# Earlier next-norm transposes in the FFN's closing down-projection, and a split of the conv layer-norm scaling around the last retention head's outputs

A Trainium2 kernel in raw Bass, reviewed for correctness before it was run.

## The reference

~~~python
import jax, jax.numpy as jnp
from jax import lax
import numpy as np
D_MODEL = 1024
BATCH = 1
SEQ = 256
DEPTH = 2
PLE_DIM = 256
D_FF = ((8 * D_MODEL // 3 + 127) // 128) * 128
CONV_CH = D_MODEL
CONV_K = 31
RET_HEADS = 4
RET_QK_DIM = D_MODEL // RET_HEADS
RET_V_DIM = 2 * D_MODEL // RET_HEADS
RET_QK = RET_HEADS * RET_QK_DIM
RET_V = RET_HEADS * RET_V_DIM
CHUNK = 128
ROPE_BASE = 10000.0
EPS = 1e-6
IN_W = 2 * CONV_CH + 2 * RET_QK + 2 * RET_V + 2 * D_MODEL
kernel_name = "hybrid_conformer_conv_retention_gated_macaron"
def rms_norm(t, g):
    tf = t.astype(jnp.float32)
    y = tf * lax.rsqrt(jnp.mean(tf * tf, axis=-1, keepdims=True) + EPS)
    return (y * g.astype(jnp.float32)).astype(t.dtype)
def layer_norm(t, g, b):
    tf = t.astype(jnp.float32)
    mu = jnp.mean(tf, axis=-1, keepdims=True)
    var = jnp.mean(jnp.square(tf - mu), axis=-1, keepdims=True)
    y = (tf - mu) * lax.rsqrt(var + EPS)
    return (y * g.astype(jnp.float32) + b.astype(jnp.float32)).astype(t.dtype)
def swiglu(t, w_gate, w_up, w_down):
    return (jax.nn.silu(t @ w_gate) * (t @ w_up)) @ w_down
def rotary(t, positions):
    half = t.shape[-1] // 2
    inv = ROPE_BASE ** (-jnp.arange(half, dtype=jnp.float32) / half)
    ang = positions.astype(jnp.float32)[..., None] * inv
    cos = jnp.cos(ang)[:, :, None, :]
    sin = jnp.sin(ang)[:, :, None, :]
    t1 = t[..., :half].astype(jnp.float32)
    t2 = t[..., half:].astype(jnp.float32)
    return jnp.concatenate([t1 * cos - t2 * sin, t2 * cos + t1 * sin], axis=-1).astype(t.dtype)
def conv_module(a, w_dw, b_dw, ln_g, ln_b, w_o):
    glu = a[..., :CONV_CH] * jax.nn.sigmoid(a[..., CONV_CH:])
    y = lax.conv_general_dilated(
        glu, w_dw[:, None, :].astype(glu.dtype), window_strides=(1,),
        padding=[(CONV_K - 1, 0)], dimension_numbers=("NWC", "WIO", "NWC"),
        feature_group_count=CONV_CH) + b_dw
    y = layer_norm(y, ln_g, ln_b)
    return jax.nn.silu(y) @ w_o
def retention(q, k, v):
    B, S, H, dk = q.shape
    dv = v.shape[-1]
    n = S // CHUNK
    log_g = jnp.log1p(-jnp.exp2(-5.0 - jnp.arange(H, dtype=jnp.float32)))
    idx = jnp.arange(CHUNK, dtype=jnp.float32)
    rel = idx[:, None] - idx[None, :]
    intra = jnp.where(rel >= 0, jnp.exp(log_g[:, None, None] * jnp.maximum(rel, 0.0)), 0.0)
    q_dec = jnp.exp(log_g[:, None] * (idx + 1.0))
    k_dec = jnp.exp(log_g[:, None] * (CHUNK - 1.0 - idx))
    chunk_dec = jnp.exp(log_g * CHUNK)
    def to_chunks(t):
        return t.astype(jnp.float32).reshape(B, n, CHUNK, H, t.shape[-1]).transpose(1, 0, 3, 2, 4)
    qc = to_chunks(q)
    kc = to_chunks(k) * (dk ** -0.5)
    vc = to_chunks(v)
    def step(state, qkv):
        qb, kb, vb = qkv
        scores = jnp.einsum("bhid,bhjd->bhij", qb, kb) * intra
        inner = jnp.einsum("bhij,bhje->bhie", scores, vb)
        cross = jnp.einsum("bhid,bhde->bhie", qb * q_dec[..., None], state)
        state = chunk_dec[:, None, None] * state + jnp.einsum(
            "bhjd,bhje->bhde", kb * k_dec[..., None], vb)
        return state, inner + cross
    s0 = jnp.zeros((B, H, dk, dv), jnp.float32)
    _, out = lax.scan(step, s0, (qc, kc, vc))
    return out.transpose(1, 0, 3, 2, 4).reshape(B, S, H, dv)
def setup_inputs(seed: int = 0) -> dict:
    key = jax.random.key(seed)
    ks = iter(jax.random.split(key, 40))
    def w(shape, fan_in):
        return jax.random.normal(next(ks), shape, jnp.float32) * (fan_in ** -0.5)
    def gain(shape):
        return 1.0 + 0.02 * jax.random.normal(next(ks), shape, jnp.float32)
    def small(shape):
        return 0.02 * jax.random.normal(next(ks), shape, jnp.float32)
    x = jax.random.normal(next(ks), (BATCH, SEQ, D_MODEL), jnp.float32)
    p = jax.random.normal(next(ks), (DEPTH, BATCH, SEQ, PLE_DIM), jnp.float32)
    offset = jax.random.randint(next(ks), (BATCH, 1), 0, 1024, dtype=jnp.int32)
    positions = offset + jnp.arange(SEQ, dtype=jnp.int32)[None, :]
    return {
        "x": x, "p": p, "positions": positions,
        "ffn1_norm": gain((DEPTH, D_MODEL)),
        "ffn1_w_gate": w((DEPTH, D_MODEL, D_FF), D_MODEL),
        "ffn1_w_up": w((DEPTH, D_MODEL, D_FF), D_MODEL),
        "ffn1_w_down": w((DEPTH, D_FF, D_MODEL), D_FF),
        "mix_norm": gain((DEPTH, D_MODEL)),
        "w_in": w((DEPTH, D_MODEL, IN_W), D_MODEL),
        "b_gates": small((DEPTH, 2, D_MODEL)),
        "conv_w": w((DEPTH, CONV_K, CONV_CH), CONV_K),
        "conv_b": small((DEPTH, CONV_CH)),
        "conv_ln_g": gain((DEPTH, CONV_CH)),
        "conv_ln_b": small((DEPTH, CONV_CH)),
        "w_conv_o": w((DEPTH, CONV_CH, D_MODEL), CONV_CH),
        "w_ret_o": w((DEPTH, RET_V, D_MODEL), RET_V),
        "w_out": w((DEPTH, D_MODEL, D_MODEL), D_MODEL),
        "ffn2_norm": gain((DEPTH, D_MODEL)),
        "ffn2_w_gate": w((DEPTH, D_MODEL, D_FF), D_MODEL),
        "ffn2_w_up": w((DEPTH, D_MODEL, D_FF), D_MODEL),
        "ffn2_w_down": w((DEPTH, D_FF, D_MODEL), D_FF),
        "ple_norm": gain((DEPTH, D_MODEL)),
        "w_ple_gate": w((DEPTH, D_MODEL, D_MODEL), D_MODEL),
        "w_ple_proj": w((DEPTH, PLE_DIM, D_MODEL), PLE_DIM),
        "ple_proj_norm": gain((DEPTH, D_MODEL)),
        "final_norm": gain((D_MODEL,)),
    }
def reference(x, p, positions, ffn1_norm, ffn1_w_gate, ffn1_w_up, ffn1_w_down,
              mix_norm, w_in, b_gates, conv_w, conv_b, conv_ln_g, conv_ln_b,
              w_conv_o, w_ret_o, w_out, ffn2_norm, ffn2_w_gate, ffn2_w_up, ffn2_w_down,
              ple_norm, w_ple_gate, w_ple_proj, ple_proj_norm, final_norm):
    B, S, _ = x.shape
    split_idx = np.cumsum([2 * CONV_CH, RET_QK, RET_QK, RET_V, RET_V, D_MODEL]).tolist()
    h = x
    for i in range(DEPTH):
        h = h + 0.5 * swiglu(rms_norm(h, ffn1_norm[i]), ffn1_w_gate[i], ffn1_w_up[i], ffn1_w_down[i])
        u = rms_norm(h, mix_norm[i])
        z = u @ w_in[i]
        a_conv, q, k, v, g_ret, z_ga, z_gb = jnp.split(z, split_idx, axis=-1)
        y_a = conv_module(a_conv, conv_w[i], conv_b[i], conv_ln_g[i], conv_ln_b[i], w_conv_o[i])
        qh = rotary(q.reshape(B, S, RET_HEADS, RET_QK_DIM), positions)
        kh = rotary(k.reshape(B, S, RET_HEADS, RET_QK_DIM), positions)
        o = retention(qh, kh, v.reshape(B, S, RET_HEADS, RET_V_DIM))
        o = o * lax.rsqrt(jnp.mean(o * o, axis=-1, keepdims=True) + EPS)
        o = (jax.nn.silu(g_ret.astype(jnp.float32)) * o.reshape(B, S, RET_V)).astype(h.dtype)
        y_b = o @ w_ret_o[i]
        m = jax.nn.sigmoid(z_ga + b_gates[i, 0]) * y_a + jax.nn.sigmoid(z_gb + b_gates[i, 1]) * y_b
        h = h + m @ w_out[i]
        h = h + 0.5 * swiglu(rms_norm(h, ffn2_norm[i]), ffn2_w_gate[i], ffn2_w_up[i], ffn2_w_down[i])
        e = rms_norm(p[i].astype(h.dtype) @ w_ple_proj[i], ple_proj_norm[i])
        gate = jax.nn.sigmoid(rms_norm(h, ple_norm[i]) @ w_ple_gate[i])
        h = h + gate * e
    return rms_norm(h, final_norm)
_drawn_inputs = setup_inputs
def setup_inputs(seed=0):
    import zlib
    import numpy as np
    out = dict(_drawn_inputs(seed))
    spreads = {}
    factors = {'ffn1_norm': 4.964,
     'mix_norm': 9.121,
     'b_gates': 8.0,
     'conv_b': 8.697,
     'conv_ln_g': 32.758,
     'conv_ln_b': 32.885,
     'ffn2_norm': 6.117,
     'ple_norm': 64.0,
     'ple_proj_norm': 39.648,
     'final_norm': 7.866}
    for name, (base, spread) in spreads.items():
        noise = np.random.default_rng([zlib.crc32(name.encode()), seed]).standard_normal(out[name].shape)
        drawn = base * np.exp(spread * noise) if base else spread * noise
        out[name] = __import__('jax').numpy.asarray(drawn.astype(out[name].dtype))
    for name, factor in factors.items():
        out[name] = (out[name] * factor).astype(out[name].dtype)
    return out
~~~

## The kernel before

This version passed the check below.

Parts that the change does not touch are left out, as marked.

~~~python
from contextlib import ExitStack
import numpy as np
import concourse.bass as bass
from concourse import mybir
ALU = mybir.AluOpType
ACT = mybir.ActivationFunctionType
F32 = mybir.dt.float32
F32R = mybir.dt.float32r
I32 = mybir.dt.int32
P = 128
DEPTH = 2
D = 1024
SEQ = 256
TB = SEQ // P
KT = D // P
D_FF = ((8 * D // 3 + 127) // 128) * 128
PLE = 256
CONV_K = 31
HEADS = 4
DK = D // HEADS
DV = 2 * D // HEADS
EPS = 1e-6
ROPE_BASE = 10000.0
HALF = DK // 2
COLS = 512
CHUNK = 2048
SLOTS = 3
FFN_UNITS = D_FF // 256
FFN1 = 0
FFN_CHUNKS = 3 * FFN_UNITS
WIN = FFN1 + FFN_CHUNKS
WIN_UNITS = 20
RET = WIN + 2 * WIN_UNITS + 1
CONVO = RET + 2 * HEADS + 1
OUT = CONVO + 4
FFN2 = OUT + 5
PLEP = FFN2 + 1
PG = FFN2 + FFN_CHUNKS
LAYER = PG + 4
EMPTY = (RET - 1, CONVO - 1)
CHUNKS = LAYER - len(EMPTY)
assert LAYER % SLOTS == 0
U_CONV, U_GATE, U_QK, U_V, U_G = 0, 4, 8, 12, 16
V_FFN1, V_MIX, V_FFN2, V_PLE, V_CONVB, V_LNG, V_LNB, V_TAPS = 0, 1, 2, 3, 4, 5, 6, 7
NVEC = 7 + CONV_K
N_FFN1, N_MIX, N_FFN2, N_PLE = range(4)
NORM_PIECES = 4 * 4
M_FFN1 = 0
M_GLU = M_FFN1 + FFN_UNITS
M_FFN2 = M_GLU + U_GATE - U_CONV
MIDS = M_FFN2 + FFN_UNITS
UNIT_ACTS = TB * (WIN_UNITS - U_QK)
MAGIC = 12582912.0
TWO_PI = 6.283185307179586
# ... lines 55 to 57 left out
PI_IN = 3.1415925
ROPE_STEPS = 17
POOL_STEPS = 14
POOL_SPLITS = tuple(WIN + n for n in (11, 13, 15, 17, 29, 31, 33, 35, 37, 39))
CONV_UNIT = 5
# ... lines 63 to 77 left out
def build_kernel(nc, stream, x, p, positions, vectors, b_gates, ple_gain, final_gain,
                 decay, inv_freq, identity, mean_matrix, out):
    ctx = ExitStack()
    with ctx:
        def sem(name):
            return ctx.enter_context(nc.semaphore(name))
# ... lines 84 to 113 left out
        PAD = CONV_K - 1
        gluT, o_gluT = at("gluT", [P, KT, PAD + SEQ])
        oT_hi, _ = at("oT_hi", [P, 4, SEQ], F32R, offset=o_gluT)
        oT_lo, _ = at("oT_lo", [P, 4, SEQ], F32R, offset=o_gluT + 4096)
        yT, o_yT = at("yT", [P, KT, SEQ])
        p_in, _ = at("p_in", [P, TB, PLE], offset=o_yT)
        hT_hi, _ = at("hT_hi", [P, 4, SEQ], F32R)
# ... lines 121 to 140 left out
        assert top[0] <= nc.sbuf_usable_end, top[0]
        channel_std, channel_mean = acted[:, 0, :], acted[:, 1, :]
        ssq = small[:, 0:4].rearrange("p (t n) -> p t n", t=TB)
        ms = small[:, 4:6]
# ... lines 145 to 156 left out
        ps = ctx.enter_context(nc.psum_tensor("ps", [P, 8, COLS], F32))
# ... lines 158 to 190 left out
        ln_rstd = sem("ln_rstd")
        normed = sem("normed")
        ln_silu = sem("ln_silu")
        ln_hi = sem("ln_hi")
# ... lines 195 to 266 left out
        def _(pe):
# ... lines 268 to 271 left out
                    rows = slice(i * COLS, (i + 1) * COLS) if col is None else slice(i * D + col, i * D + col + COLS)
                    for a, b in ((lhs_hi, w_hi), (lhs_hi, w_lo), (lhs_lo, w_hi)):
                        steps.append((a[:, kt, toks(t)], b[:, s, rows]))
                for n, (a, b) in enumerate(steps):
                    mm = pe.matmul(ps[:, bank, :], a, b, start=first and n == 0, stop=last and n == len(steps) - 1)
                return mm
            def half_unit(c, layer, banks, lhs_hi, lhs_lo, second, j=0, before=(), between=()):
                pe.wait_ge(lo_done[slot(c)], nth(c, layer, j) + 2)
                kts = range(4, 8) if second else range(4)
                for t in range(TB):
                    if before:
                        pe.wait_ge(before[0], before[1] + t)
                    mm = product(banks[t], lhs_hi, lhs_lo, kts, t, c, not second, second)
                    if t == 1:
                        mm.then_inc(used[slot(c)], 1)
                    elif second:
                        mm.then_inc(tb0_done, 1)
                    if t == 0:
                        for do in between:
                            do()
            def first_unit(c, layer, banks, lhs_hi, lhs_lo, ready, pieces, rest):
                half_unit(c, layer, banks, lhs_hi, lhs_lo, False, before=(ready, pieces + 1), between=(rest,))
                half_unit(c + 1, layer, banks, lhs_hi, lhs_lo, True, before=(ready, pieces + 3))
            def rows_chunk(c, layer, lhs, kts, first, last, j=0, after=None, before=None):
                pe.wait_ge(lo_done[slot(c)], nth(c, layer, j) + 2)
                for i in range(4):
                    n, t = half_of(i)
                    if before and i in before:
                        pe.wait_ge(*before[i])
                    mm = product(i, *lhs, kts, t, c, first, last, col=n * COLS)
                    if i == 3:
                        mm.then_inc(used[slot(c)], 1)
                    elif last:
                        mm.then_inc(piece_done, 1)
                    if after and i in after:
                        after[i]()
            def transpose4(bank, pieces):
                for n, a in enumerate(pieces):
                    mm = pe.transpose(ps[:, bank, n * P:(n + 1) * P], a, ident[:, :])
                return mm
            def norm_transposes(layer, q, pieces=range(4)):
                for i in pieces:
                    n, t = half_of(i)
                    pe.wait_ge(h_ready, layer * NORM_PIECES + q * 4 + i + 1)
                    if i >= 2:
                        pe.wait_ge(norm_g, layer * NORM_PIECES + q * 4 + i - 1)
                    transpose4(T0 + i % 2, [h[:, t, n * COLS + k * P:n * COLS + (k + 1) * P] for k in range(4)]
                               ).then_inc(norm_T, 1)
            def mid_transposes(layer, n):
                pe.wait_ge(mid_ready, layer * 2 * MIDS + 2 * n + 2)
                transpose4(T0, [mid[:, t, k * P:(k + 1) * P] for k in range(2) for t in range(TB)]
                           ).then_inc(mid_T, 1)
            def ffn(layer, F, q, mids, next_q):
                hT = (hT_hi, hT_lo)
                def down(c, j, kts=range(2), first=False, last=False, unit=0, after=None):
                    pe.wait_ge(mid_lo, layer * 2 * FFN_UNITS + (FFN_UNITS if F else 0) + unit + j + 1)
                    rows_chunk(c, layer, hT, kts, first, last, j=j, after=after)
                first_unit(F - 1 if F else F, layer, (4, 5) if F else (2, 3), uT_hi, uT_lo, norm_lo, layer * NORM_PIECES + q * 4,
                           lambda: norm_transposes(layer, q, (2, 3)))
                if F:
                    rows_chunk(PLEP, layer, (hT_hi, hT_lo), range(2), True, True)
                    mid_transposes(layer, mids)
                half_unit(F + 2, layer, (4, 5), uT_hi, uT_lo, False)
                if not F:
                    mid_transposes(layer, mids)
                half_unit(F + 3, layer, (4, 5), uT_hi, uT_lo, True)
                if F:
                    pe.wait_ge(e_evac, layer * 4 + 4)
                down(F + 4, 0, first=True)
                mid_transposes(layer, mids + 1)
                with pe.Fori(1, FFN_UNITS - 2) as j:
                    half_unit(F + 2, layer, (4, 5), uT_hi, uT_lo, False, j=j)
                    half_unit(F + 3, layer, (4, 5), uT_hi, uT_lo, True, j=j)
                    down(F + 4, j)
                    mid_transposes(layer, mids + 1 + j)
                j = FFN_UNITS - 2
                half_unit(F + 2, layer, (4, 5), uT_hi, uT_lo, False, j=j)
                half_unit(F + 3, layer, (4, 5), uT_hi, uT_lo, True, j=j)
                down(F + 4, j, after={1: lambda: mid_transposes(layer, mids + 1 + j)})
                down(F + FFN_CHUNKS - 1, 0, kts=range(2, 4), last=True, unit=FFN_UNITS - 1,
                     after={2: lambda: norm_transposes(layer, next_q, (0,)),
                            3: lambda: norm_transposes(layer, next_q, (1,))})
            def head_scores(layer, hd):
                bank = 4 if hd else T0
                pe.wait_ge(qk_evac, layer * 8 + 8)
                for k in range(2):
                    pe.matmul(ps[:, bank, 0:SEQ], kT[:, 2 * hd + k, 0:P], qT[:, 2 * hd + k, :],
                              start=k == 0, stop=k == 1)
                for k in range(2):
                    mm = pe.matmul(ps[:, bank, SEQ:SEQ + P], kT[:, 2 * hd + k, P:SEQ], qT[:, 2 * hd + k, P:SEQ],
                                   start=k == 0, stop=k == 1)
                mm.then_inc(score_done, 1)
            def head_values(layer, hd):
                pe.wait_ge(decayed, layer * HEADS + hd + 1)
                cv = slice(hd * DV, (hd + 1) * DV)
                pe.matmul(ps[:, 4, :], scores[:, 0:P], v[:, 0, cv], start=True, stop=True).then_inc(pv_done, 1)
                pe.matmul(ps[:, 5, :], scores[:, P:SEQ], v[:, 0, cv], start=True, stop=False)
                pe.matmul(ps[:, 5, :], scores[:, SEQ:3 * P], v[:, 1, cv], start=False, stop=True).then_inc(pv_done, 1)
            def head_transposes(layer, hd):
                for t in range(TB):
                    pe.wait_ge(head_ready, layer * 8 + 2 * hd + t + 1)
                    transpose4(T1 - t, [scaled[:, t, k * P:(k + 1) * P] for k in range(4)]).then_inc(head_T, 1)
            def m_transposes(layer, pieces):
                for i in pieces:
                    n, t = half_of(i)
                    pe.wait_ge(m_ready, layer * 4 + i + 1)
                    if i >= 2:
                        pe.wait_ge(m_lo, layer * 4 + i - 1)
                    transpose4(T0 + i % 2, [gate_a[:, t, n * COLS + k * P:n * COLS + (k + 1) * P] for k in range(4)]
                               ).then_inc(m_T, 1)
            def warm_up(times):
                for _ in range(times):
                    pe.transpose(ps[:, 5, 0:P], ident[:, :], ident[:, :])
            for s in range(SLOTS):
                pe.sem_inc(used[s], 1)
            pe.wait_ge(consts, 16)
            warm_up(31)
            pe.wait_ge(x_landed[0], 16)
            pe.sem_inc(h_ready, 2)
            norm_transposes(0, N_FFN1, (0, 1))
            warm_up(34)
            pe.wait_ge(x_landed[1], 16)
            pe.sem_inc(h_ready, 2)
            with pe.Fori(0, DEPTH) as layer:
                ffn(layer, FFN1, N_FFN1, M_FFN1, N_MIX)
                for u in range(WIN_UNITS):
                    banks = (u % 3 * 2, u % 3 * 2 + 1)
                    w = u - 3
                    if U_CONV <= w < U_GATE:
                        pe.wait_ge(mid_ready, layer * 2 * MIDS + 2 * M_GLU + 2 * w + 2)
                    elif U_GATE <= w < U_QK:
                        pe.wait_ge(gate_pre, layer * 8 + 2 * (w - U_GATE) + 2)
                    elif U_QK <= w:
                        pe.wait_ge(unit_act, layer * UNIT_ACTS + 2 * (w - U_QK) + 2)
                    if u == 0:
                        first_unit(WIN, layer, banks, uT_hi, uT_lo, norm_lo, layer * NORM_PIECES + N_MIX * 4,
                                   lambda: norm_transposes(layer, N_MIX, (2, 3)))
                    else:
                        half_unit(WIN + 2 * u, layer, banks, uT_hi, uT_lo, False)
                        half_unit(WIN + 2 * u + 1, layer, banks, uT_hi, uT_lo, True)
                    if U_CONV < u <= U_GATE:
                        if u - 1 > U_CONV:
                            pe.wait_ge(mid_hi, layer * MIDS + M_GLU + u - 1)
                        mid_transposes(layer, M_GLU + u - 1)
                    if U_QK + 2 <= u < U_QK + 6:
                        w = u - 2 - U_QK
                        pe.wait_ge(roped_ready, layer * 4 + w + 1)
                        for t in range(TB):
                            if w:
                                pe.wait_ge(qk_evac, layer * 8 + 2 * (w - 1) + t + 1)
                            transpose4(T0 + t, [roped[:, t, k // 2, k % 2, :] for k in range(4)]).then_inc(qk_T, 1)
                    if u == 17:
                        head_scores(layer, 0)
                    if u == 18:
                        pe.wait_ge(unit_act, layer * UNIT_ACTS + 2 * (17 - U_QK) + 2)
                        head_values(layer, 0)
                    if u == 19:
                        head_transposes(layer, 0)
                        head_scores(layer, 1)
                pe.wait_ge(unit_act, layer * UNIT_ACTS + UNIT_ACTS - 2)
                for hd in range(HEADS):
                    if hd == 2:
# ... lines 434 to 451 left out
                    rows_chunk(RET + 2 * hd, layer, lhs, range(2), hd == 0, False,
                               before={t: (head_lo, layer * 8 + 2 * hd + t + 1) for t in range(TB)},
                               after={1: next_values} if more else None)
                    if hd == 0:
                        pe.wait_ge(consts_late, 32)
# ... lines 457 to 459 left out
                    rows_chunk(RET + 2 * hd + 1, layer, lhs, range(2, 4), False, not more,
                               after={1: next_transposes} if more else None)
                half_unit(CONVO, layer, (4, 5), uT_hi, uT_lo, False, before=(convT_lo, layer * 4 + 1))
                half_unit(CONVO + 1, layer, (4, 5), uT_hi, uT_lo, True, before=(convT_lo, layer * 4 + 3))
# ... lines 464 to 467 left out
                pe.wait_ge(ret_gated, layer * 4 + 4)
                first_unit(OUT, layer, (2, 3), mT_hi, mT_lo, m_lo, layer * 4, lambda: m_transposes(layer, (2, 3)))
                pe.wait_ge(p_landed, layer * 16 + 16)
                transpose4(T0, [p_in[:, t, k * P:(k + 1) * P] for k in range(2) for t in range(TB)]).then_inc(p_T, 1)
                half_unit(OUT + 2, layer, (0, 1), mT_hi, mT_lo, False)
                pe.wait_ge(p_lo, layer + 1)
                norm_transposes(layer, N_FFN2, (0,))
                norm_transposes(layer, N_FFN2, (1,))
                half_unit(OUT + 3, layer, (0, 1), mT_hi, mT_lo, True)
                ffn(layer, FFN2, N_FFN2, M_FFN2, N_PLE)
                first_unit(PG, layer, (4, 5), uT_hi, uT_lo, norm_lo, layer * NORM_PIECES + N_PLE * 4,
                           lambda: norm_transposes(layer, N_PLE, (2, 3)))
                half_unit(PG + 2, layer, (0, 1), uT_hi, uT_lo, False)
                def next_norm():
                    with pe.If(DEPTH - 1 - layer):
                        norm_transposes(layer + 1, N_FFN1, (0, 1))
                half_unit(PG + 3, layer, (0, 1), uT_hi, uT_lo, True, between=(next_norm,))
        T_FFN1 = 0
        T_WIN = T_FFN1 + FFN_UNITS
        T_CONVO = T_WIN + WIN_UNITS
        T_OUT = T_CONVO + 2
        T_FFN2 = T_OUT + 2
        T_PG = T_FFN2 + FFN_UNITS
        T_LAYER = T_PG + 2
# ... lines 492 to 503 left out
        def _(act):
# ... lines 505 to 649 left out
            with act.Fori(0, DEPTH) as layer:
# ... lines 651 to 678 left out
                for hd in range(HEADS):
                    if hd == 3:
                        for i in range(2):
                            act.wait_ge(normed, layer * 2 + i + 1)
                            for k in range(4 * i, 4 * i + 4):
                                a = act.activation(yT[:, k, :], yT[:, k, :], ACT.Silu, bias=vec[:, V_LNB, k:k + 1],
                                                   scale=vec[:, V_LNG, k:k + 1])
                            a.then_inc(ln_silu, 1)
                            act.wait_ge(ln_silu, layer * 2 + i + 1)
                            act.activation(uT_hi[:, 4 * i:4 * i + 4, :], yT[:, 4 * i:4 * i + 4, :], ACT.Copy
                                           ).then_inc(ln_hi, 1)
                    if hd == 2:
                        act.wait_ge(mean_done, layer * 2 + 2)
                        act.activation(channel_std, ps[:, T1, 0:SEQ], ACT.Sqrt, bias=eps_tile[:, 0:1]).then_inc(std_ready, 1)
                        act.preload_act_table(ACT.Silu)
                    split_hi(ahead(RET + 2 * hd), layer)
# ... lines 695 to 702 left out
                    if hd == 0:
                        for i in range(2):
                            act.wait_ge(centred, layer * 2 + i + 1)
                            act.activation(centred_sq[:, 4 * i:4 * i + 4, :], yT[:, 4 * i:4 * i + 4, :], ACT.Square
                                           ).then_inc(squared, 1)
                    if hd == 1:
# ... lines 709 to 760 left out
        def _(dve):
# ... lines 762 to 766 left out
            def gains(layer, q, pieces):
                g = vec_ple if q == N_PLE else vec[:, (V_FFN1, V_MIX, V_FFN2)[q], :]
                for i in pieces:
# ... lines 770 to 773 left out
                    dve.tensor_tensor(scaled[:, i % 2, :].rearrange("p (k t) -> p k t", k=4),
                                      ps[:, T0 + i % 2, :].rearrange("p (k t) -> p k t", k=4),
                                      g[:, 4 * n:4 * n + 4].unsqueeze(2).to_broadcast([P, 4, P]), ALU.mult
                                      ).then_inc(norm_g, 1)
            def norm_los(layer, q, pieces):
# ... lines 779 to 785 left out
            def gated_product(layer, n, bank, j=0):
                for t in range(TB):
                    dve.wait_ge(acted_ready, layer * 2 * MIDS + 2 * (n + j) + t + 1)
                    dve.scalar_tensor_tensor(mid[:, t, :], ps[:, bank + t, 256:512], rstd[:, t:t + 1], acted[:, t, :],
                                             ALU.mult, ALU.mult).then_inc(mid_ready, 1)
            def ffn(layer, F, mids):
                def mid_lower(k, to=0):
# ... lines 793 to 805 left out
                if F:
                    dve.wait_ge(e_r, layer + 1)
                    dve.wait_ge(gain_landed, 32 * layer + 32)
                    for t in range(TB):
                        dve.scalar_tensor_tensor(e_buf[:, t, :], e_buf[:, t, :], r_e[:, t:t + 1], gain_e[:, :],
                                                 ALU.mult, ALU.mult).then_inc(e_normed, 1)
                with dve.Fori(1, FFN_UNITS - 1) as j:
                    unit(j)
                mid_lower(FFN_UNITS - 1, 2)
            def ffn_residual(layer, F, i):
                n, t = half_of(i)
                last_piece(dve, layer, i, P_FFN2 if F else P_FFN1, F + FFN_CHUNKS - 1)
                dve.scalar_tensor_tensor(h[:, t, cols(n)], ps[:, i, :], 0.5, h[:, t, cols(n)], ALU.mult, ALU.add
                                         ).then_inc(h_ready, 1)
            def after_ffn(layer, F, q):
# ... lines 821 to 831 left out
            def conv_taps(layer):
                dve.wait_ge(mid_hi, layer * MIDS + M_FFN2)
                dve.wait_ge(padded, layer + 1)
                for m in range(CONV_K * KT):
# ... lines 836 to 838 left out
                    if tap == 0:
                        op = dve.tensor_scalar(yT[:, k, :], src, weight, vec[:, V_CONVB, k:k + 1], ALU.mult, ALU.add)
                    else:
                        dve.wait_ge(conv_step, layer * CONV_K * KT + m - KT + 1)
                        op = dve.scalar_tensor_tensor(yT[:, k, :], src, weight, yT[:, k, :], ALU.mult, ALU.add)
                    op.then_inc(conv_step, 1)
                    yield
            def win_unit(layer, w):
# ... lines 847 to 851 left out
                elif w < U_QK:
# ... lines 853 to 856 left out
                    for t in range(TB):
                        unit_block(dve, layer, t, T_WIN + w, last)
                        dve.scalar_tensor_tensor(dest[:, t, cols(g % 2)], ps[:, bank + t, :], rstd[:, t:t + 1],
                                                 gate_bias[:, cols(g)], ALU.mult, ALU.add).then_inc(gate_pre, 1)
            def decay_scores(layer, hd):
                dve.wait_ge(score_done, layer * HEADS + hd + 1)
                dve.wait_ge(consts_late, 32)
                bank = 4 if hd else T0
                dve.tensor_tensor(scores[:, 0:SEQ], ps[:, bank, 0:SEQ], decay_sb[:, hd, :], ALU.mult)
                dve.tensor_tensor(scores[:, SEQ:3 * P], ps[:, bank, SEQ:3 * P], decay_sb[:, hd, 0:P], ALU.mult
                                  ).then_inc(decayed, 1)
            def head_outputs(layer, hd):
                dve.wait_ge(head_r, layer * HEADS + hd + 1)
                dve.wait_ge(unit_act, layer * UNIT_ACTS + 2 * (U_G - U_QK + hd) + 2)
                for t in range(TB):
                    dve.scalar_tensor_tensor(scaled[:, t, :], ps[:, 4 + t, :], r_head[:, t:t + 1],
                                             swish_g[:, t, hd * DV:(hd + 1) * DV], ALU.mult, ALU.mult
                                             ).then_inc(head_ready, 1)
            def head_los(layer, hd):
                for t in range(TB):
                    dve.wait_ge(head_hi, layer * 8 + 2 * hd + t + 1)
                    hi, lo = head_T_parts[hd % 2]
                    dve.tensor_tensor(lo[:, :, toks(t)], ps[:, T1 - t, :].rearrange("p (k t) -> p k t", k=4),
                                      hi[:, :, toks(t)].bitcast(F32), ALU.subtract).then_inc(head_lo, 1)
            def m_los(layer, pieces):
                for i in pieces:
                    n, t = half_of(i)
                    dve.wait_ge(m_hi, layer * 4 + i + 1)
                    dve.tensor_tensor(mT_lo[:, 4 * n:4 * n + 4, toks(t)],
                                      ps[:, T0 + i % 2, :].rearrange("p (k t) -> p k t", k=4),
                                      mT_hi[:, 4 * n:4 * n + 4, toks(t)].bitcast(F32), ALU.subtract
                                      ).then_inc(m_lo, 1)
            def conv_branch(layer, n):
                for t in range(TB):
                    unit_block(dve, layer, t, T_CONVO + n, CONVO + 2 * n + 1)
                    dve.wait_ge(gate_act, layer * 4 + n + 1)
                    dve.tensor_tensor(gate_a[:, t, cols(n)], ps[:, (4, 0)[n] + t, :], gate_a[:, t, cols(n)], ALU.mult
                                      ).then_inc(conv_gated, 1)
                for t in range(TB):
                    dve.wait_ge(conv_gated, layer * 4 + 2 * n + t + 1)
                    dve.tensor_tensor(gate_a[:, t, cols(n)], gate_a[:, t, cols(n)], gate_b[:, t, cols(n)], ALU.add
                                      ).then_inc(m_ready, 1)
            done = [0]
            def step(op):
                done[0] += 1
                op.then_inc(start_step, 1)
                dve.wait_ge(start_step, done[0])
            for s in range(SLOTS):
                dve.sem_inc(lo_done[s], 1)
            dve.wait_ge(rope_in, 32)
            step(dve.tensor_copy(pos_f[:, :], pos_i[:, :]))
            for t in range(TB):
                step(dve.tensor_scalar(angle[:, t, :], inv_sb[:, :], pos_f[:, t:t + 1], None, ALU.mult))
            step(dve.tensor_scalar(turns[:, :, :], angle[:, :, :], 1.0 / TWO_PI, MAGIC, ALU.mult, ALU.add))
            step(dve.tensor_scalar(turns_c[:, :, :], angle[:, :, :], 1.0 / TWO_PI, 0.25, ALU.mult, ALU.add))
            step(dve.tensor_scalar(turns[:, :, :], turns[:, :, :], -MAGIC, None, ALU.add))
            step(dve.tensor_scalar(turns_c[:, :, :], turns_c[:, :, :], MAGIC, -MAGIC, ALU.add, ALU.add))
            for buf, keep in ((turns, 0), (turns_c, 1)):
                src = angle[:, :, :]
                for n, c in enumerate((C1, C2, C3)):
                    acc = junk[:, keep * 256:keep * 256 + 256].rearrange("p (t f) -> p t f", t=TB)
                    step(dve.scalar_tensor_tensor(acc, buf[:, :, :], -c, src, ALU.mult, ALU.add))
                    src = acc
                step(dve.tensor_scalar(acc, acc, TWO_PI / 4 if keep else 0.0, PI_IN, ALU.add, ALU.min))
                step(dve.tensor_scalar(buf[:, :, :], acc, -PI_IN, None, ALU.max))
            assert done[0] == ROPE_STEPS, done[0]
            dve.wait_ge(vec_landed, 16)
            gains(0, N_FFN1, (0,))
            split_lo(0, 0)
            norm_los(0, N_FFN1, (0,))
            gains(0, N_FFN1, (1,))
            norm_los(0, N_FFN1, (1,))
            with dve.Fori(0, DEPTH) as layer:
                for i in (2, 3):
                    gains(layer, N_FFN1, (i,))
                    norm_los(layer, N_FFN1, (i,))
                ffn(layer, FFN1, M_FFN1)
                after_ffn(layer, FFN1, N_MIX)
                taps = None
                for u in range(WIN_UNITS):
                    if u:
                        win_unit(layer, u - 1)
                    if u == 18:
                        decay_scores(layer, 0)
                    if u == 19:
                        head_outputs(layer, 0)
                    if u == CONV_UNIT:
                        taps = conv_taps(layer)
                    for half, c in enumerate((ahead(WIN + 2 * u), ahead(WIN + 2 * u + 1))):
                        if c not in POOL_SPLITS:
                            split_lo(c, layer)
                        for _ in range(conv_steps(u, half)):
                            next(taps, None)
                        if u == 19 and not half:
                            head_los(layer, 0)
                            decay_scores(layer, 1)
                for hd in range(HEADS):
                    if hd == 3:
                        for n in range(2):
                            dve.wait_ge(ln_hi, layer * 2 + n + 1)
                            for t in range(TB):
                                part = (slice(None), slice(4 * n, 4 * n + 4), toks(t))
                                dve.tensor_tensor(uT_lo[part], yT[part], uT_hi[part].bitcast(F32), ALU.subtract
                                                  ).then_inc(convT_lo, 1)
                    split_lo(ahead(RET + 2 * hd), layer)
                    if hd == 2:
                        dve.wait_ge(std_ready, layer + 1)
                        dve.reciprocal(channel_std, channel_std).then_inc(ln_rstd, 1)
                        dve.wait_ge(ln_rstd, layer + 1)
                        for i in range(2):
                            part = yT[:, 4 * i:4 * i + 4, :]
                            dve.tensor_tensor(part, part, channel_std.unsqueeze(1).to_broadcast([P, 4, SEQ]),
                                              ALU.mult).then_inc(normed, 1)
                    if hd + 1 < HEADS:
                        head_outputs(layer, hd + 1)
                    if hd == 0:
                        dve.wait_ge(mean_copied, layer + 1)
                        for i in range(2):
                            part = yT[:, 4 * i:4 * i + 4, :]
                            dve.tensor_tensor(part, part, channel_mean.unsqueeze(1).to_broadcast([P, 4, SEQ]),
                                              ALU.subtract).then_inc(centred, 1)
                    if hd + 1 < HEADS:
                        head_los(layer, hd + 1)
                    if hd + 2 < HEADS:
                        decay_scores(layer, hd + 2)
                    split_lo(ahead(RET + 2 * hd + 1), layer)
                for i in range(4):
                    n, t = half_of(i)
                    last_piece(dve, layer, i, P_RET, RET + 7)
                    dve.wait_ge(gate_act, layer * 4 + n + 3)
                    dve.tensor_tensor(gate_b[:, t, cols(n)], ps[:, i, :], gate_b[:, t, cols(n)], ALU.mult
                                      ).then_inc(ret_gated, 1)
                split_lo(CONVO + 2, layer)
                split_lo(CONVO + 3, layer)
                conv_branch(layer, 0)
                split_lo(OUT, layer)
                m_los(layer, (0, 1))
                split_lo(OUT + 1, layer)
                conv_branch(layer, 1)
                split_lo(OUT + 2, layer)
                m_los(layer, (2, 3))
                split_lo(OUT + 3, layer)
                def out_residual(n):
                    for t in range(TB):
                        unit_block(dve, layer, t, T_OUT + n, OUT + 2 * n + 1)
                        dve.tensor_tensor(h[:, t, cols(n)], ps[:, (2, 0)[n] + t, :], h[:, t, cols(n)], ALU.add
                                          ).then_inc(h_ready, 1)
                out_residual(0)
                dve.wait_ge(p_hi, layer + 1)
                dve.tensor_tensor(hT_lo[:, 0:2, :], ps[:, T0, :].rearrange("p (k t) -> p k t", k=2),
                                  hT_hi[:, 0:2, :].bitcast(F32), ALU.subtract).then_inc(p_lo, 1)
                split_lo(FFN2 - 1, layer)
                gains(layer, N_FFN2, (0, 1))
                norm_los(layer, N_FFN2, (0, 1))
                split_lo(FFN2, layer)
                out_residual(1)
                for i in (2, 3):
                    gains(layer, N_FFN2, (i,))
                    norm_los(layer, N_FFN2, (i,))
                split_lo(PLEP, layer)
                ffn(layer, FFN2, M_FFN2)
                dve.wait_ge(ple_landed, 16 * layer + 16)
                after_ffn(layer, FFN2, N_PLE)
                split_lo(PG + 2, layer)
                split_lo(PG + 3, layer)
                with dve.If(DEPTH - 1 - layer):
                    split_lo(LAYER, layer)
                dve.wait_ge(e_normed, layer * TB + TB)
                for n in range(2):
                    for t in range(TB):
                        dve.wait_ge(pg_act, layer * 4 + 2 * n + t + 1)
                        dve.tensor_tensor(gate_b[:, t, cols(n)], gate_b[:, t, cols(n)], e_buf[:, t, cols(n)], ALU.mult
                                          ).then_inc(pg_prod, 1)
                        dve.wait_ge(pg_prod, layer * 4 + 2 * n + t + 1)
                        dve.tensor_tensor(h[:, t, cols(n)], h[:, t, cols(n)], gate_b[:, t, cols(n)], ALU.add
                                          ).then_inc(h_ready, 1)
                    if n == 0:
                        with dve.If(DEPTH - 1 - layer):
                            dve.wait_ge(vec_landed, 16 * layer + 32)
                            gains(layer + 1, N_FFN1, (0, 1))
                            norm_los(layer + 1, N_FFN1, (0, 1))
            for t in range(TB):
                dve.wait_ge(rstd_ready, DEPTH * 4 + t + 1)
                for n in range(2):
                    dve.scalar_tensor_tensor(e_buf[:, t, cols(n)], h[:, t, cols(n)], rstd[:, t:t + 1], gain_f[:, cols(n)],
                                             ALU.mult, ALU.mult).then_inc(out_ready, 1)
        @block.gpsimd
        def _(pool):
            def split_lo(c, layer):
                s = slot(c)
                pool.wait_ge(hi_done[s], nth(c, layer) + 1)
                pool.tensor_tensor(w_lo[:, s, :], raw[:, s, :], w_hi[:, s, :].bitcast(F32), ALU.subtract
                                   ).then_inc(lo_done[s], 1)
            def inverse_root(mean, with_eps, result, steps):
                pool.tensor_tensor(with_eps, mean, eps_tile, ALU.add).then_inc(pool_step, 1)
                pool.wait_ge(pool_step, steps + 1)
# ... lines 1053 to 1068 left out
            pool.wait_ge(preset, 3)
            zeros = zero.unsqueeze(1).to_broadcast([P, KT, PAD])
            split_lo(1, 0)
            pool.wait_ge(trig, 2)
            with pool.Fori(0, DEPTH) as layer:
# ... lines 1074 to 1082 left out
                for w in range(4):
# ... lines 1084 to 1087 left out
                    t1, t2 = z[:, :, :, 0, :], z[:, :, :, 1, :]
                    cos = cos_sb[:, :, :].unsqueeze(2).to_broadcast([P, TB, 2, HALF])
                    sin = sin_sb[:, :, :].unsqueeze(2).to_broadcast([P, TB, 2, HALF])
                    pa, pb = prod_a[:, :, :, :], prod_b[:, :, :, :]
                    last = layer * 20 + 5 * w
                    pool.tensor_tensor(pa, t1, cos, ALU.mult).then_inc(rope_step, 1)
                    pool.tensor_tensor(pb, t2, sin, ALU.mult).then_inc(rope_step, 1)
                    pool.wait_ge(rope_step, last + 2)
                    pool.tensor_tensor(roped[:, :, :, 0, :], pa, pb, ALU.subtract).then_inc(rope_step, 1)
                    pool.wait_ge(rope_step, last + 3)
                    pool.tensor_tensor(pa, t2, cos, ALU.mult).then_inc(rope_step, 1)
                    pool.tensor_tensor(pb, t1, sin, ALU.mult).then_inc(rope_step, 1)
                    pool.wait_ge(rope_step, last + 5)
                    pool.tensor_tensor(roped[:, :, :, 1, :], pa, pb, ALU.add).then_inc(roped_ready, 1)
                for c in POOL_SPLITS[4:]:
                    split_lo(c, layer)
                for hd in range(HEADS):
                    if hd == 1:
                        pool.wait_ge(conv_step, (layer + 1) * CONV_K * KT)
                        pool.wait_ge(used[slot(RET - 2)], nth(RET - 2, layer) + 2)
                        sum_tiles(layer, yT, 0)
                    if hd == 2:
                        pool.wait_ge(squared, layer * 2 + 2)
# ... lines 1111 to 1173 left out
def kernel(**inputs):
# ... lines 1175 to 1190 left out
    args = [nc.dram_tensor(n, a.shape, mybir.dt.from_np(a.dtype), kind="ExternalInput").ap() for n, a in arrays.items()]
    out = nc.dram_tensor("out", (1, SEQ, D), F32, kind="ExternalOutput").ap()
# ... lines 1193 to 1195 left out
~~~

## The change

The PE should start transposing the first two pieces of the updated residual one product sooner in the last down chunk of each FFN, so that the next norm's chain begins earlier. On the vector engine, the second half of the conv branch's multiplication by the reciprocal standard deviation moves behind `head_outputs` of head 3. Head 3's transposes then start sooner. The arithmetic and the number of instructions stay the same.

~~~diff
--- before.py
+++ after.py
@@ -348,10 +348,10 @@
                 half_unit(F + 2, layer, (4, 5), uT_hi, uT_lo, False, j=j)
                 half_unit(F + 3, layer, (4, 5), uT_hi, uT_lo, True, j=j)
                 down(F + 4, j, after={1: lambda: mid_transposes(layer, mids + 1 + j)})
                 down(F + FFN_CHUNKS - 1, 0, kts=range(2, 4), last=True, unit=FFN_UNITS - 1,
-                     after={2: lambda: norm_transposes(layer, next_q, (0,)),
-                            3: lambda: norm_transposes(layer, next_q, (1,))})
+                     after={1: lambda: norm_transposes(layer, next_q, (0,)),
+                            2: lambda: norm_transposes(layer, next_q, (1,))})
             def head_scores(layer, hd):
                 bank = 4 if hd else T0
                 pe.wait_ge(qk_evac, layer * 8 + 8)
                 for k in range(2):
@@ -949,8 +949,12 @@
                             next(taps, None)
                         if u == 19 and not half:
                             head_los(layer, 0)
                             decay_scores(layer, 1)
+                def normalised(i):
+                    part = yT[:, 4 * i:4 * i + 4, :]
+                    dve.tensor_tensor(part, part, channel_std.unsqueeze(1).to_broadcast([P, 4, SEQ]), ALU.mult
+                                      ).then_inc(normed, 1)
                 for hd in range(HEADS):
                     if hd == 3:
                         for n in range(2):
                             dve.wait_ge(ln_hi, layer * 2 + n + 1)
@@ -962,14 +966,13 @@
                     if hd == 2:
                         dve.wait_ge(std_ready, layer + 1)
                         dve.reciprocal(channel_std, channel_std).then_inc(ln_rstd, 1)
                         dve.wait_ge(ln_rstd, layer + 1)
-                        for i in range(2):
-                            part = yT[:, 4 * i:4 * i + 4, :]
-                            dve.tensor_tensor(part, part, channel_std.unsqueeze(1).to_broadcast([P, 4, SEQ]),
-                                              ALU.mult).then_inc(normed, 1)
+                        normalised(0)
                     if hd + 1 < HEADS:
                         head_outputs(layer, hd + 1)
+                    if hd == 2:
+                        normalised(1)
                     if hd == 0:
                         dve.wait_ge(mean_copied, layer + 1)
                         for i in range(2):
                             part = yT[:, 4 * i:4 * i + 4, :]
~~~

## The check

The check is the build for the chip, then a run in the instruction-level simulator with its race detector on. The run must end, and the outputs must be finite and agree with the reference within bounds. The ways it can end:

A. it passes
B. a data race: two accesses to the same memory (SBUF, PSUM or DRAM) that nothing orders, a PSUM bank conflict among them
C. a semaphore race: a wait that different increments can meet, or an increment or clear that is not ordered with a wait and can change what the wait sees
D. deadlock or hang: instructions wait on each other for ever, whether the build finds the cycle, the simulator stops, or the run times out
E. NaN or inf turns up in an output or on the way
F. wrong values: finite, but they differ from the reference by more than the check allows
G. a read of memory that was never written or still holds another tile's data, or an access out of bounds
H. the build refuses the kernel: no space, an operand or instruction that the hardware rules do not allow, or a check of the builder such as low-precision accumulation
I. the chip stops the program with an error

## The review, before the run

**PE waits inside the last down chunk (largest deadlock risk).** `norm_transposes(layer, next_q, (0,))` now runs after product 1 and piece 1 after product 2. Each waits `h_ready >= layer * NORM_PIECES + q * 4 + i + 1`.
- Piece 0 needs `ffn_residual(0)`, which reads bank 0. Product 0 has already incremented `piece_done`.
- Piece 1 needs `ffn_residual(1)`, which reads bank 1. Product 1 has signalled before the PE waits.
- New constraint: residual 0 must not need product 2, and residual 1 must not need product 3, which raises `used[slot(c)]`.
- With c = F+FFN_CHUNKS-1, among the splits only that of c+3 needs that `used`. In FFN2, c+3 is `PG + 2`, split after `after_ffn` returns. In FFN1 it is WIN+2, which fits `ahead(WIN)` in the later loop.
- Chunks c+1 and c+2 reuse slots of c-2 and c-1, whose products precede this chunk.
- A wait of residual 0 on product 3 would already have hung the earlier version.

The body of `after_ffn` is not shown, so its order between residuals 0 and 1 deserves the least trust. Residual-first orders work, and so does residual 0, gains 0, residual 1.

**Banks T0 and T1.** Before product 0, `down` waits `mid_lo` for all FFN_UNITS, so both readers of the last mid transpose in T0 are finished. T1 was last read by the gains of piece 3 of the previous norm. The PE passed `norm_lo` for that piece in `first_unit`. Products 2 and 3 write banks 2 and 3, so no accumulation group shares a bank with the transposes.

**Counts.** `norm_T` still rises once per piece in the same order. `h_ready` targets for N_MIX are 5..8 and for N_PLE 13..16 per layer, matching four residual increments each. `piece_done` and `used` increments do not move.

**Orderings that could be lost.** `norm_T` of piece 0 no longer implies product 2, and that of piece 1 no longer implies product 3. Residuals 2 and 3 take their own `last_piece` waits. The next norm writes `uT_hi`/`uT_lo`, whose gate/up reads end before this chunk; products 2 and 3 read `hT`.

**Layer-norm split.** `normed` still gets two increments per layer in part order. ScalarE waits `layer * 2 + i + 1` before touching part i. `ln_rstd` orders the reciprocal before both halves. `channel_std` lies in `acted`, and every later ScalarE write there follows its own wait for the second `normed`.

**Possible new cycle.** `normed` 2 now follows `head_outputs(layer, 3)`, which waits `head_r`. ScalarE's hd == 3 block waits `normed` 2, so head 3's squares must come before that block.
- Head 0's outputs are consumed at u == 19, before the head loop, so iteration hd serves head hd+1.
- The visible hd == 3 code goes from the Silu block straight to `split_hi(ahead(RET + 6))`, apparently CONVO.
- CONVO shares a slot with RET+6, whose products need head 3. Squares issued after that split would already have hung the earlier version.

Head 3's squares therefore fall at hd == 2 or earlier, and the cycle does not close.

**T1 during head 3.** ScalarE reads the variance from T1 before `std_ready`. DVE waits `std_ready` and finishes `normalised(0)` before `head_outputs(3)`, so `head_transposes` still writes T1 after that read. `head_ready` no longer implies the second half is done, but its consumers touch `scaled`, T0/T1 and the head parts, not `yT`.

**Concurrency on yT.** ScalarE may work on tiles 0..3 while DVE scales tiles 4..7. They are disjoint.

**Build and numerics.** The closure has the same operands and shapes; there are no new buffers, dtypes or semaphores. Values are unchanged, and every read has the same writer.

Chances: A 90%, B 3%, C 1%, D 4%, E 0.3%, F 0.7%, G 0.4%, H 0.4%, I 0.2%.

Forecast: A.

## The result

The version passed the check.

## Which parts matter

Each of these was run through the same check:

- the change without its part at lines 352 to 353 (from `after={2: lambda: norm_transposes(layer, next_q, (0,)),`) of the kernel before: passed the check
- the change without its part at lines 966 to 972 (from `for i in range(2):`) of the kernel before: passed the check

## Why

The full change passed, and so did each part run without the other. The two parts therefore hold separately and together under the simulator and its race detector.

**Transposes among the last products.** In `rows_chunk`, the code after product i runs once product i has been issued. With `last=True`, products 0 to 2 raise `piece_done`, and product 3 raises `used[slot(c)]`.

The PE now issues products 0 and 1, the transposes of piece 0, product 2, the transposes of piece 1, then product 3. Piece i waits `h_ready, layer * NORM_PIECES + q * 4 + i + 1`, and that count comes from `ffn_residual(layer, F, i)`, which reads `ps[:, i, :]`.

The waiter for piece 0 stands after product 1, and the waiter for piece 1 stands after product 2. Neither needs a product the PE has yet to issue, provided that `last_piece` for i = 0 and 1 waits for nothing later than product i, and that `after_ffn` puts no wait on a later product ahead of these two residuals. Its body and that of `after_ffn` are left out, and the pass shows that the two orders fit.

The old placement waited for piece 1 after product 3, so it would have tolerated a residual 1 that needed product 3. The new one would not: the PE would wait before product 3 while DVE waited for product 3. Putting piece 3 in the second slot would hang in the same way, because its residual reads bank 3 (not run).

**Banks.** The transposes write `T0 + i % 2`. Before product 0, `down` waits until `mid_lo` reaches all `FFN_UNITS` of this FFN, so the last mid transpose has been read. `first_unit` waits `norm_lo` up to the fourth piece (`pieces + 3` plus t), so the previous norm's banks have been read too. The remaining products write banks 2 and 3. The values of `T0` and `T1` are not in the printed lines.

**Split of the scaling.** `normalised(0)` still runs first, and each call raises `normed` once. ScalarE's `act.wait_ge(normed, layer * 2 + i + 1)` therefore still stands for part i. Had the calls been swapped, ScalarE would have been free to apply Silu to tiles 0 to 3 before they were scaled (not run).

The waits on `std_ready` and `ln_rstd` stay ahead of both halves and ahead of `head_outputs(layer, 3)`. DVE therefore still passes `std_ready` before `head_ready` lets the PE overwrite T1, which ScalarE reads for `channel_std`. Moving the whole block behind `head_outputs` would have dropped that path (not run).

What is new in this part is that the second `normed` now follows the two waits of `head_outputs(layer, 3)`, on `head_r` for head 3 and on the layer's last `unit_act`. ScalarE waits for that `normed` count at `hd == 3`, so anything ScalarE feeds into either wait must come earlier in its code. Those lines are left out. The pass shows that no cycle closes.

**Not settled.** No run shows whether the change saves time, or which left-out line orders the residuals in `after_ffn`.

## On a chip

The Trainium skill's page "PSUM — Partial Sum Buffer" says hardware neither arbitrates nor stalls when two engines meet in one bank and quadrant, so the separation of the transposes from the residual reads rests on banks and semaphores alone; the pass supports it, but nothing shown was run on a chip. The page "SBUF — State Buffer" says a VectorE instruction with two SBUF inputs contends with a GpSimd instruction that reads SBUF, so whether moving `normalised(1)` wins time is open on a chip.

## The review in hindsight

The forecast was right, with 90% on A. One deciding step set the position of each wait against its product: "Product 0 has already incremented `piece_done`" and "Product 1 has signalled before the PE waits". The other excluded the new cycle through `normed` by noting that head 3's squares behind the split of CONVO "would already have hung the earlier version".

One line is true but covers less than the list it closes. The review named two new constraints: residual 0 must not need product 2, and residual 1 must not need product 3. Its closing line, "A wait of residual 0 on product 3 would already have hung the earlier version", proves neither. The old order put piece 0 after product 2 and piece 1 after product 3, so the earlier pass could not rule them out.

What supports them is the per-product `piece_done` increment and the review's own bullets on which splits need that `used`, together with a `last_piece` body that is left out. The review did name the nearby `after_ffn` as the place deserving least trust.

## What to carry to other kernels

When a wait moves earlier in one engine's stream, list the instructions it has jumped over and check that whatever the wait needs does not depend on any of them. The fact that the old order ran does not answer this, because it tolerated more. When work that raises a semaphore moves behind other waits, follow the waiter of that semaphore and make sure it does not stand before what the new waits need. Keep the order of increments matched to the buffer parts that the waits count.
